# A change to a kernel

A Trainium2 kernel in Tile. Each change is traced through the code before it is run; then its result is given, and at the end why.

## The inputs

From the reference program:

~~~python
D_MODEL = 1024
BATCH = 1
SEQ = 2048
DEPTH = 1
CHUNK = 64
POOL_WIDTH = D_MODEL // 2
POOL_GROUPS = 4
POOL_GROUP_DIM = POOL_WIDTH // POOL_GROUPS
POOL_WINDOWS = (2, 4, 8, 16)
CONV_WIDTH = D_MODEL // 2
CONV_K = 31
D_FF = 4 * D_MODEL
IN_COLS = POOL_WIDTH + 2 * CONV_WIDTH + 2 * D_MODEL
EPS = 1e-6
kernel_name = "hybrid_pool_conformer_conv_gated_block"
_drawn_inputs = setup_inputs
def setup_inputs(seed: int = 0) -> dict:
    key = jax.random.key(seed)
    ks = jax.random.split(key, 20)
    L, D = DEPTH, D_MODEL
    nrm = lambda k, shape, fan_in: jax.random.normal(k, shape, jnp.float32) * (fan_in ** -0.5)
    gain = lambda k, shape: 1.0 + 0.05 * jax.random.normal(k, shape, jnp.float32)
    return {
        "x": jax.random.normal(ks[0], (BATCH, SEQ, D), jnp.float32),
        "norm_mix_pre": gain(ks[1], (L, D)),
        "w_in": nrm(ks[2], (L, D, IN_COLS), D),
        "pool_w": nrm(ks[3], (L, POOL_GROUPS, POOL_GROUP_DIM, POOL_GROUP_DIM), POOL_GROUP_DIM),
        "pool_scale": gain(ks[4], (L, POOL_WIDTH)),
        "w_pool_out": nrm(ks[5], (L, POOL_WIDTH, D), POOL_WIDTH),
        "conv_w": nrm(ks[6], (L, CONV_K, CONV_WIDTH), CONV_K),
        "conv_b": 0.02 * jax.random.normal(ks[7], (L, CONV_WIDTH), jnp.float32),
        "conv_ln_g": gain(ks[8], (L, CONV_WIDTH)),
        "conv_ln_b": 0.02 * jax.random.normal(ks[9], (L, CONV_WIDTH), jnp.float32),
        "w_conv_out": nrm(ks[10], (L, CONV_WIDTH, D), CONV_WIDTH),
        "w_o": nrm(ks[11], (L, D, D), D),
        "norm_mix_post": gain(ks[12], (L, D)),
        "norm_mlp_pre": gain(ks[13], (L, D)),
        "w_up": nrm(ks[14], (L, D, D_FF), D),
        "w_down": nrm(ks[15], (L, D_FF, D), D_FF),
        "norm_mlp_post": gain(ks[16], (L, D)),
    }
def setup_inputs(seed=0):
    import zlib
    import numpy as np
    out = dict(_drawn_inputs(seed))
    spreads = {}
    factors = {'conv_b': 3.583, 'conv_ln_b': 6.818}
    for name, (base, spread) in spreads.items():
        noise = np.random.default_rng([zlib.crc32(name.encode()), seed]).standard_normal(out[name].shape)
        drawn = base * np.exp(spread * noise) if base else spread * noise
        out[name] = __import__('jax').numpy.asarray(drawn.astype(out[name].dtype))
    for name, factor in factors.items():
        out[name] = (out[name] * factor).astype(out[name].dtype)
    return out
~~~

## The kernel

This version passes the check below. Parts that the changes do not touch are left out, as marked.

~~~python
from contextlib import ExitStack, contextmanager, nullcontext
import concourse.bass as bass
import concourse.tile as tile
from concourse import mybir
from concourse._compat import with_exitstack
from concourse.masks import make_identity
F32 = mybir.dt.float32
F32R = mybir.dt.float32r
I32 = mybir.dt.int32
AF = mybir.ActivationFunctionType
ALU = mybir.AluOpType
NOSYNC = mybir.DependencyInfo(mybir.DependencyClass.NoSync, mybir.DependencyReason.SCHED_ONLY)
P = 128
D = 1024
SEQ = 2048
T = 512
G = T // P
TB = 1024
NB = SEQ // TB
DC = D // P
CPS = DC // 2
CW = 512
CC = CW // P
TAPS = 31
DFF = 4096
SLABS = DFF // D
WINDOWS = (2, 4, 8, 16)
HALO = 16
EPS = 1e-6
AHEAD = 260
# ... lines 31 to 34 left out
C_PSC = 8
C_CB = 12
C_LG = 16
C_LB = 20
C_POST = 24
C_MPRE = 32
C_MPOST = 40
C_CNT = 48
C_CW = C_CNT + 4 * HALO
NCONST = C_CW + CC * TAPS
# ... lines 45 to 53 stand in the diff
def block_kernel(
    ctx: ExitStack,
    tc: tile.TileContext,
    xt: bass.AP,
    xm: bass.AP,
    w_in: bass.AP,
    w_pool: bass.AP,
    w_po: bass.AP,
# ... lines 62 to 67 left out
):
    nc = tc.nc
    def pool(name, bufs, stack=ctx, **kw):
        return stack.enter_context(tc.tile_pool(name=name, bufs=bufs, **kw))
    PS = dict(space=bass.MemoryType.PSUM)
    p_const = pool("const", 1)
    p_dram = pool("dram", 1, space=bass.MemoryType.DRAM)
    p_sm = pool("psm", 2)
    p_wr = pool("pwr", 4)
# ... lines 77 to 82 left out
    def nm(s):
        seq[0] += 1
        return f"{s}_{seq[0]}"
    def mk(pl, tag, dt=F32, shape=(P, TB)):
        return pl.tile(list(shape), dt, tag=tag, name=nm(tag))
    def dram(tag, shape=(P, TB), dt=F32):
        return p_dram.tile(list(shape), dt, tag=nm(tag), name=nm(tag))
    def two(ap):
        return ap.rearrange("p (c t) -> p c t", c=2)
    def per_token(ap):
        return ap.unsqueeze(1).to_broadcast([P, 2, T])
    def add(o, a, b):
        return nc.vector.tensor_tensor(o, a, b, op=ALU.add)
    def sub(o, a, b):
        return nc.vector.tensor_tensor(o, a, b, op=ALU.subtract)
    def mul(o, a, b):
        return nc.vector.tensor_tensor(o, a, b, op=ALU.mult)
    def load(o, src):
        return nc.sync.dma_start(o, src)
    def aside(o, src):
# ... lines 103 to 108 stand in the diff
        return i
    def ordered(i):
        to = marks.get(mybir.EngineType.PE)
        if to is not None:
            tc.add_manual_dep(i.ins, to.name, NOSYNC, reason="main line")
        return i
    @contextmanager
    def behind():
        traced = nc.cur_bb.bb.instructions
        last, at = traced[-1], dict(marks)
        yield
        start = next(k for k in reversed(range(len(traced))) if traced[k] is last) + 1
        for i in traced[start:]:
            to = at.get(i.engine, at.get(mybir.EngineType.PE))
# ... lines 123 to 129 left out
    nc.gpsimd.memset(inv_d, 1.0 / D)
    inv_c = p_const.tile([P, 1], F32, tag="invc", name="inv_c")
    nc.gpsimd.memset(inv_c, 1.0 / CW)
    vd = [dram("vd", (P, TAPS - 1 + SEQ)) for _ in range(CC)]
    ud = [dram("ud", (P, HALO + SEQ)) for _ in range(CC)]
    def clear_halos():
        zero = mk(p_ws, "ws")[:, : TAPS - 1]
        nc.gpsimd.memset(zero, 0.0)
        for c in range(CC):
            load(vd[c][:, : TAPS - 1], zero)
            load(ud[c][:, :HALO], zero[:, :HALO])
    sad, sbd, mad, x1d = (
        {(b, c, t): dram(tag) for b in range(NB) for c in range(CPS) for t in (0, 1)}
        for tag in ("sad", "sbd", "mad", "x1d")
    )
    yd, zd, mxd = (
        {(b, c, p): dram(tag, dt=dt) for b in range(NB) for c in range(CC) for p in parts}
        for tag, dt, parts in (("yd", F32, (0,)), ("zd", F32, (0,)), ("mxd", F32, (0,)))
    )
    fd, lod = {}, {}
    def col(i):
        return cst[:, i : i + 1]
    def split(src, pl, tag):
        hi = mk(pl, tag, F32R)
        lo = mk(pl, tag, F32R)
        nc.scalar.copy(hi, src)
        sub(lo, src, f32(hi))
        return hi, lo
    def split_w(src, n=TB, low=None):
        hi = mk(p_wh, "wh", F32R)
        lo = mk(p_wl, "wl", F32R)
        nc.scalar.copy(hi[:, :n], src[:, :n])
        if low is None:
            sub(lo[:, :n], src[:, :n], f32(hi[:, :n]))
        else:
            load(f32(lo), low)
        return hi, lo
    ahead = [AHEAD]
    def load_w(src, key):
        with tc.high_priority(offset=ahead[0]):
            raw = mk(p_wr, "wr")
            load(raw, src)
            known = kept.get((key, "low"))
            w = split_w(raw) if known is None else None
            if key is None:
                return w
        if w is None:
            with tc.high_priority(offset=260):
                w = split_w(raw, low=known)
        if known is None:
            kept[key, "low"] = dram("kept")
            later.append((kept[key, "low"], f32(w[1])))
        return w
# ... lines 183 to 192 left out
    def matmuls(ps, w, at, rhs, start=True, stop=True, main=True):
        order = passes(len(rhs))
        for n, (wp, k, xp) in enumerate(order):
            i = nc.tensor.matmul(
                ps,
                w[wp][:, (at + k) * P : (at + k + 1) * P],
                rhs[k][xp],
                start=start and n == 0,
                stop=stop and n == len(order) - 1,
                skip_group_check=True,
            )
            if main and n == 0:
                ordered(i)
        return i
    def psum(lab):
        return ps_mm.tile([P, TB], F32, tag="mm", name=nm(lab))
    def cell_rhs(cells):
        return [
            tuple(part[:, c * T : (c + 1) * T] for part in cell) for cell in cells for c in (0, 1)
        ]
    def product(ps, w, cells, start=True, stop=True):
        rhs = cell_rhs(cells)
        i = [matmuls(ps[:, q * T : (q + 1) * T], w, 4 * q, rhs, start, stop) for q in (0, 1)]
        mark(i[1])
    def weight_parts(src, key, b, keep, raw):
        s = {}
        def get(q):
            if q not in raw:
                raw[q] = mk(p_wr, "wr")
                load(raw[q], src[q])
            return raw[q]
        def minus(a, b, op=sub):
# ... lines 225 to 227 left out
        def source(i):
            if i in (1, 2, 4):
                return get({1: 0, 2: 1, 4: 3}[i])
            if (key, i, "sum") in kept and b:
                if ("s", i) not in raw:
                    raw["s", i] = mk(p_wr, "wr")
                    load(raw["s", i], kept[key, i, "sum"])
                return raw["s", i]
            if i == 7:
                return minus(get(0), get(2))
            if i in (5, 6) and 1 not in s:
                s[1] = minus(get(2), get(3), add)
            if i == 6:
                s[2] = minus(s[1], get(0))
# ... lines 242 to 244 left out
            return minus(get(1), s[2])
        def save(i, what, tile):
            kept[key, i, what] = dram("kept")
            later.append((kept[key, i, what], f32(tile)))
        def part(i):
            with tc.high_priority(offset=ahead[0]):
                for q in {1: (0,), 2: (1,), 4: (3,), 7: (0, 2), 5: (2, 3), 6: (2, 3, 0), 3: (1,)}[i]:
                    if (key, i, "sum") not in kept or not b:
# ... lines 253 to 265 stand in the diff
                if keep == "sums" and i not in (1, 2, 4):
                    save(i, "sum", t)
            return w
        return part
    def token_parts(ops, raw, pl, tag, tmp):
        def minus(a, b):
            o = mk(*tmp)
            sub(o, a, b)
# ... lines 274 to 276 left out
        def both(i, cells):
            ops[i] = []
            for j in J:
                ops[i].append(split(cells(j), pl, tag))
                yield
        t1, t2 = {}, {}
        def first(j):
# ... lines 284 to 290 left out
        yield from both(5, first)
# ... lines 292 to 295 left out
    class Parts:
# ... lines 297 to 301 left out
        def some(self, raw, n):
            self.raw = raw
            for _ in range(n):
                self.step()
        def need(self, i):
            while len(self.ops.get(i, ())) < 2:
                next(self.gen)
            return self.ops[i]
    class Octet:
        def __init__(self, src, u, b, parts, sink, lab, keep=None, raw=None):
            self.parts, self.sink, self.lab = parts, sink, lab
            self.raw = raw or {}
            self.weight = weight_parts(src[u], (lab, u), b, keep, self.raw)
            self.ps = {}
# ... lines 316 to 322 stand in the diff
            if then is not None:
                self.parts.need(then)
            acc = {1: "x", 2: "z", 6: "x", 5: "y", 7: "x", 3: "y", 4: "x"}[i]
            if i in (1, 2, 5):
                self.ps[acc] = psum(self.lab)
            ps = self.ps[acc]
            product(ps, w, cells, start=i in (1, 2, 5), stop=i in (2, 3, 4))
            flush()
            if i == 1:
                self.s1 = self.held(ps)
                if self.s2 is not None:
                    self.sink(0, 0, self.s2, self.s1)
            elif i == 2 and self.s1 is None:
                self.s2 = self.held(ps)
            elif i == 2:
                self.sink(0, 0, ps, self.s1)
            elif i == 6:
                self.s6 = self.held(ps)
            elif i == 5:
                self.s5 = self.held(ps)
            elif i == 7:
                self.sink(1, 1, ps, self.s5)
            elif i == 3:
                self.sink(0, 1, ps, self.s6)
            else:
                self.sink(1, 0, ps, None)
            bg()
    def run_octets(octets, bg):
# ... lines 351 to 357 stand in the diff
        return mk(p_sm, tag, dt, (P, 2 * G))[:, :n]
    def root_acc(st, ss, inv_n, at=0, start=None, stop=True):
        for g in range(G):
            nc.tensor.matmul(
                st[:, at + g : at + g + 1], ss[:, g * P : (g + 1) * P], inv_n,
                start=start is None or (start and g == 0), stop=stop, skip_group_check=True,
            )
    def root_psum():
        return mk(ps_rb, "rb", F32, (P, T))
# ... lines 367 to 380 left out
    def root_dve(st, q=None, mean=None):
# ... lines 382 to 385 left out
        if mean is not None:
            nc.vector.tensor_scalar(a, st, mean, EPS, op0=ALU.mult, op1=ALU.add)
        elif q is None:
            nc.vector.tensor_scalar(a, st, EPS, None, op0=ALU.add)
        else:
# ... lines 391 to 394 left out
            nc.vector.tensor_scalar(a, t2, SQ**-2, EPS, op0=ALU.mult, op1=ALU.add)
        y = sm("sy", I32)
        nc.vector.tensor_scalar(y, a.bitcast(I32), -0.5, MAGIC, op0=ALU.mult, op1=ALU.add)
        y = f32(y)
        def step(op, x, c, z, tag, o=ALU.mult):
# ... lines 400 to 410 left out
        h = step(ALU.mult, h, -0.5 * 0.375**3, a, "s2")
# ... lines 412 to 417 left out
    def spread_dve(y, tmp):
        yh, yl = small("sp", G, F32R), small("sq", G, F32R)
        nc.vector.tensor_copy(yh, y)
        sub(yl, y, f32(yh))
# ... lines 422 to 424 left out
        for i, part in enumerate((yh, yl)):
            nc.vector.tensor_tensor(
                dg[:, i * T : (i + 1) * T].rearrange("p (g q) -> p g q", g=G),
                f32(ident).unsqueeze(1).to_broadcast([P, G, P]),
                f32(part).unsqueeze(2).to_broadcast([P, G, P]),
                op=ALU.mult,
            )
        return dg
    def spread_pe(dg, w=None):
        rb = mk(ps_rb, "rb", F32, (P, T))
        if isinstance(dg, tuple):
# ... lines 436 to 442 left out
        for i in (0, 1):
            nc.tensor.matmul(
                rb, ones if w is None else w, dg[:, i * T : (i + 1) * T],
# ... lines 446 to 449 left out
        with tc.high_priority(offset=URGENT):
# ... lines 451 to 464 left out
        def add(self, src, scale=1.0):
            sq = mk(*self.tmp)
            nc.scalar.activation(sq, src, AF.Square, scale=scale)
            if self.ss is None:
                self.ss = sq
            else:
                add(self.ss, self.ss, sq)
# ... lines 472 to 483 left out
    BIG, TR = (p_big, "big"), (p_tr, "tr")
    W = HALO + TB
    def tr(dt=F32):
        return mk(*TR, dt)
# ... lines 488 to 497 left out
    def lazily(make):
        kept = {}
        def get(c, t):
            if (c, t) not in kept:
                kept[c, t] = make(c, t)
            return kept[c, t]
# ... lines 504 to 544 left out
        before = traced[-1]
# ... lines 546 to 552 left out
    def first_octet():
        raw, cells = {}, {}
        def raw_cell(c, t):
            hi, lo = mk(*BIG, F32R), mk(*BIG, F32R)
# ... lines 557 to 587 left out
        def gate_of(t, ps):
            o = scaled(t, ps)
            mark(nc.scalar.activation(o, o, AF.Sigmoid))
            return o
        def gated(t, ps, sg):
            o = scaled(t, ps)
            mul(o, o, sg)
            for i in (0, 1):
                at = TAPS - 1 + t * T
                load(vd[i][:, at : at + T], o[:, i * T : (i + 1) * T])
        LOW = {0: 1, 1: 2, 3: 4}
        with tc.high_priority(offset=URGENT), in_turn():
            load(cst, params)
            for what in ((0, 0), 0, (1, 0), (2, 0), 1, (3, 0), 2, 3) + ORDER_X[CPS:]:
                if isinstance(what, tuple):
                    load_x(0, x0, (what,))
                else:
                    raw[what] = mk(p_wr, "wr")
# ... lines 606 to 618 left out
            for c in range(CPS):
                raw_cell(c, 1)
            sqs = first_squares(1)
            for u, q in ((1, 0), (1, 1), (2, 1), (2, 0)):
                ahead_raw[u - 1][q] = mk(p_wr, "wr")
                load(ahead_raw[u - 1][q], w_in[u, q])
        b00 = block(0, 0)
        with tc.high_priority(offset=URGENT), in_turn():
            first_spread(0, y)
        b10 = block(1, 0)
        with tc.high_priority(offset=URGENT), in_turn():
# ... lines 630 to 634 left out
        with tc.high_priority(offset=URGENT), in_turn():
            first_spread(1, y)
            for _ in range(4):
# ... lines 638 to 640 left out
        with tc.high_priority(offset=URGENT), in_turn():
# ... lines 642 to 645 left out
    def first_parts(ops):
        def make(c, t):
            x = x0[c, t]
            with tc.high_priority(offset=URGENT) if t else nullcontext():
                for i in (0, 1):
                    s = slice(i * T, (i + 1) * T)
                    nc.vector.scalar_tensor_tensor(
                        x[:, s], x[:, s], col(C_PRE + 2 * c + i), r0[t], op0=ALU.mult, op1=ALU.mult
                    )
            return x
        return token_parts(ops, lazily(make), *BIG, TR)
    r_in = {}
    def in_stats(b):
        r = mk(p_ss, "r", F32, (P, W))[:, :TB]
        for t in (0, 1):
            st = yield from token_squares(b, t)
            yield 1
            def got(_, rb):
                nc.scalar.copy(r[:, t * T : (t + 1) * T], rb)
            yield from spread_steps(root_dve(st, mean=1.0 / D), TR, 4, got)
        r_in[b] = r
    def input_parts(b, ops):
        x = load_x(b, {})
        r = r_in[b]
        def make(c, t):
            gained(x[c, t], x[c, t], C_PRE, c)
            mul(two(x[c, t]), two(x[c, t]), per_token(r[:, t * T : (t + 1) * T]))
            return x[c, t]
        yield from token_parts(ops, lazily(make), *BIG, TR)
    def block_out(a, b):
# ... lines 676 to 682 stand in the diff
            sg = {}
            def sink(m, t, ps, s):
                g = block_out(ps, s)
                if m == 0:
                    sg[t] = g if s is not None else tr()
                    mark(nc.scalar.activation(sg[t], g, AF.Sigmoid))
                else:
                    sg[t, 1] = g
                if t in sg and (t, 1) in sg:
                    o = sg[t]
                    mul(o, o, sg[t, 1])
                    for i in (0, 1):
                        at = TAPS - 1 + b * TB + t * T
                        load(vd[2 * u + i][:, at : at + T], o[:, i * T : (i + 1) * T])
            return Octet(w_in, u, b, parts, sink, "glu", "sums", raw[u - 1] if not b else None)
        return [one(u) for u in ((0, 1) if b else (1,))]
    def pool_in(b, parts, raw=None):
        def sink(m, t, ps, s):
            o = block_out(ps, s)
            if o is ps:
                o = tr()
                mark(nc.scalar.copy(o, ps))
            for i in (0, 1):
                at = HALO + b * TB + t * T
                load(ud[2 * m + i][:, at : at + T], o[:, i * T : (i + 1) * T])
        return [Octet(w_in, 2, b, parts, sink, "pool", "sums", raw)]
    def gate(b, parts, at, to, lab, keep):
        def one(u):
            def sink(m, t, ps, s):
                g = block_out(ps, s)
                o = tr() if g is ps else g
                mark(nc.scalar.activation(o, g, AF.Sigmoid))
                store(to[b, u + 2 * m, t], o)
            return Octet(w_in, at + u, b, parts, sink, lab, keep)
        return [one(0), one(1)]
    sums = {}
    def conv_steps(b, groups, ahead=True):
        def get(c):
            v = window(TAPS - 1 + TB)
            load(v, vd[c][:, b * TB : b * TB + TAPS - 1 + TB])
            return v
        v = None
        for c in groups:
            if v is None:
                v = get(c)
                yield 1
            nv = None
            acc = mk(p_y, "y")
            for k in range(TAPS):
                wk = col(C_CW + c * TAPS + k)
                if k == 0:
                    nc.vector.tensor_scalar(
                        acc, v[:, :TB], wk, col(C_CB + c), op0=ALU.mult, op1=ALU.add
                    )
                else:
                    nc.vector.scalar_tensor_tensor(
                        acc, v[:, k : k + TB], wk, acc, op0=ALU.mult, op1=ALU.add
                    )
                if ahead and k == 15 and c != groups[-1]:
                    nv = get(c + 1)
                yield
            v = nv
            if c == 0:
                sums[b] = mk(p_ss, "sm")
                nc.vector.tensor_copy(sums[b], acc)
            else:
                add(sums[b], sums[b], acc)
            load(yd[b, c, 0], acc)
            yield
    def norm_steps(b, lag):
        yield 3
        sh, sl = split(sums[b], *TR)
# ... lines 755 to 757 left out
        def prefetch(c):
            y[c] = tr()
# ... lines 760 to 762 left out
        for t in (0, 1):
            s = slice(t * T, (t + 1) * T)
            rb = mk(ps_rb, "rb", F32, (P, T))
            nc.tensor.matmul(rb, ones, sh[:, s], start=True, stop=False)
            nc.tensor.matmul(rb, ones, sl[:, s], start=False, stop=True)
            nc.scalar.activation(mu[:, s], rb, AF.Copy, scale=1.0 / CW)
        yield 1
        ss = mk(p_ss, "sm")
        for c in range(CC):
            if c + 2 < CC:
                prefetch(c + 2)
            sub(y[c], y[c], mu)
            load(yd[b, c, 0], y[c])
            sq = ss if c == 0 else tr()
# ... lines 777 to 783 left out
        halves = [ss[:, t * T : (t + 1) * T] for t in (0, 1)]
        def got(t, rb):
            nc.scalar.copy(r[:, t * T : (t + 1) * T], rb)
        yield from inv_rms_steps(halves, inv_c, TR, lag, got)
# ... lines 788 to 790 left out
        for c in range(CC + 1):
            if c < CC:
                if c + 1 < CC:
                    prefetch(c + 1)
                mul(y[c], y[c], r)
                sg[c] = tr()
                nc.scalar.activation(
                    sg[c], y[c], AF.Sigmoid, scale=col(C_LG + c), bias=col(C_LB + c)
                )
                nc.scalar.activation(
                    y[c], y[c], AF.Identity, scale=col(C_LG + c), bias=col(C_LB + c)
                )
            if c:
                mul(y[c - 1], y[c - 1], sg[c - 1])
# ... lines 805 to 815 stand in the diff
            load(s, ud[g][:, b * TB : b * TB + W])
            load(u, ud[g][:, HALO + b * TB : HALO + b * TB + TB])
            return s, u
        s, u = get(0)
        yield 1
        for g in range(CC):
            w, m = WINDOWS[g], 1
            while m < w:
                lo = HALO - (w - 2 * m)
                s2 = window(W) if alone or m in (2, 8) else mk(p_ss, "r", F32, (P, W))
                add(s2[:, lo:], s[:, lo:], s[:, lo - m : W - m])
                s, m = s2, 2 * m
                yield
            if b == 0:
                mul(
                    s[:, HALO : HALO + w],
                    s[:, HALO : HALO + w],
                    cst[:, C_CNT + g * HALO : C_CNT + g * HALO + w],
                )
# ... lines 835 to 853 stand in the diff
        return hi, lo
    def parted(hi, lo):
        nc.scalar.copy(hi, f32(lo))
        sub(lo, f32(lo), f32(hi))
        return hi, lo
    def fetch(d, b):
        with tc.high_priority(offset=60):
            cells = [cell_of(d[b, c, 0], (BIG, BIG)) for c in range(CC)]
            return [parted(*c) for c in cells]
    def fetch_spread(d, b):
        homes = [BIG] * CC + [(p_ws, "ws")] * 2 + [TR] * 2
        cells = [cell_of(d[b, c, 0], (homes[c], homes[CC + c])) for c in range(CC)]
        return [parted(*c) for c in cells]
    def half(cells, t):
        return [tuple(p[:, t * T : (t + 1) * T] for p in hl) for hl in cells]
    def ahead_by_one(keys, fetch_one, n=1):
        coming = []
        for i, k in enumerate(keys):
            while len(coming) <= n and i + len(coming) < len(keys):
                coming.append(fetch_one(keys[i + len(coming)]))
            yield k, coming.pop(0)
    def branch_a(b, mixed, bg):
        def gate_of(k):
            sg = tr()
            load(sg, sad[(b, *k)])
            return sg
# ... lines 880 to 886 stand in the diff
            mark(i)
            flush()
            with tc.high_priority(offset=URGENT):
                mark(mul(sg, ps, sg))
            load(mad[b, c, t], sg)
            bg()
    def merge(b, bg, made=none):
        z = fetch(zd, b)
        merged = {}
        def gate_of(k):
            sg, ma = tr(), tr()
            with tc.high_priority(offset=100) if b else nullcontext():
# ... lines 899 to 901 left out
        keys = [(c, t) for c in range(CPS) for t in (0, 1)]
        for (c, t), (sg, ma) in ahead_by_one(keys, gate_of, 1 + b):
            if t == 0:
                w = load_w(w_co[c], ("co", c))
            ps = psum("B")
            for q in (0, 1):
                i = matmuls(ps[:, q * T : (q + 1) * T], w, CC * q, half(z, t))
            mark(i)
            flush()
            mark(mul(sg, ps, sg))
            if b:
                merged[c, t] = mk(*BIG)
                add(merged[c, t], sg, ma)
                made(merged, {(1, 1): 2, (2, 0): 1, (2, 1): 1, (3, 0): 1}.get((c, t), 0))
            else:
                add(sg, sg, ma)
                merged[c, t] = split(sg, *BIG)
            bg()
        return merged
    q2 = {}
    def out_proj(b, merged, halves, bg, made, early=none):
# ... lines 923 to 930 left out
        raw = lazily(make)
        for ts in halves:
            sq = {t: Squares(TR) for t in ts}
            for c in range(CPS):
                ws = [load_w(w_o[c % 2, 2 * (c // 2) + i], ("wo", c, i)) for i in (0, 1)]
                for t in ts:
                    ps = psum("wo")
                    for i in (0, 1):
                        for k in (0, 1):
                            i_mm = matmuls(
                                ps[:, i * T : (i + 1) * T], ws[k], 4 * i,
# ... lines 942 to 944 left out
                    mark(i_mm)
# ... lines 946 to 949 left out
                    bg()
# ... lines 951 to 956 left out
            for t in ts:
                for c in range(CPS):
                    x[c, t] = mk(*BIG)
                    aside(x[c, t], xt[b, c, t])
            def roots(ts=ts, sq=sq):
                def got(k, rb):
                    rbs[ts[k]] = rb
                with tc.high_priority(offset=URGENT):
# ... lines 965 to 973 left out
    WO = tuple((o, i) for i in ((1, 2),) for o in (0, 1) for i in (1, 2))
    WO += tuple((o, i) for i in (6, 7, 4, 5, 3) for o in (0, 1))
    def merged_parts(ops, cells):
        raw = lambda c, t: cells[c, t]
# ... lines 978 to 982 left out
        def part(i, j, x):
# ... lines 984 to 1010 left out
    def out_weights(u):
        src, s = w_o[u], {}
        def get(q):
            t = mk(p_wr, "wr")
            load(t, src[q])
            return t
# ... lines 1017 to 1033 left out
        def part(i):
# ... lines 1035 to 1038 left out
    def out_proj_2(b, cells, made):
# ... lines 1040 to 1042 left out
        ps, held = {}, {}
# ... lines 1044 to 1049 left out
        raw = lazily(make)
        def hold(key, p):
            held[key] = tr()
            mark(nc.scalar.copy(held[key], p))
        def sink(c, t, p, s):
            o[c, t] = mk(*BIG)
            if s is not None:
                with tc.high_priority(offset=300):
                    mark(add(o[c, t], p, s))
# ... lines 1059 to 1061 left out
        def fetch_x(t):
            for c in range(CPS):
                x[c, t] = mk(*BIG)
                load(x[c, t], xt[b, c, t])
        def roots(t):
            def got(_, rb):
                rbs[t] = rb
            with tc.high_priority(offset=URGENT):
# ... lines 1070 to 1076 left out
        for n, (u, i) in enumerate(WO):
# ... lines 1078 to 1080 left out
            if i in (1, 2, 5):
                ps[k] = psum("wo")
# ... lines 1083 to 1087 left out
            elif i == 2:
                sink(u, 0, p, held[u, 1])
            elif i == 4:
                sink(u + 2, 0, p, None)
            elif i == 5:
                sink(u + 2, 1, p, held[u, 7])
            else:
                sink(u, 1, p, held[u, 6])
# ... lines 1096 to 1103 left out
            with behind():
                for _ in range(STEPS.get((u, i), 0)):
# ... lines 1106 to 1109 left out
    def mlp_scale(b, buf):
        st = None
        for t in (0, 1):
            sq = Squares(buf)
            for c in range(0, CPS, 2):
                x = [mk(*buf) for _ in (0, 1)]
# ... lines 1116 to 1130 left out
        for t in (0, 1):
            q2[b, t] = q[:, t * G : (t + 1) * G]
        yield
    def mlp_up(b, parts):
        def one(u):
            f = {}
            late = (b and u >= 2) or u >= 4
# ... lines 1138 to 1144 stand in the diff
                f[m, t] = o
                def keep(i, cell, how=load):
                    fd[b, u, i] = dram("fd")
                    how(fd[b, u, i], cell)
                if (m, t) != (0, 1) or not late:
                    keep((m, t), o, store)
                if len(f) == 3 and (1, 0) not in f:
                    d = tr()
                    sub(d, f[1, 1], f[0, 1])
                    keep("t3", d)
                    if late:
                        sub(f[0, 1], f[0, 1], f[0, 0])
                        keep("t1", f[0, 1])
                    if late:
                        e = f["e"] = tr()
                        add(e, d, f[0, 0])
                        keep("t2", e)
                if late and (m, t) == (1, 0):
                    h = tr()
                    sub(h, o, f["e"])
                    keep("t4", h)
            return Octet(w_up, u, b, parts, sink, "up", "sums" if u < 2 else None)
        return [one(u) for u in range(2 * SLABS)]
    def chain_of(*gens):
        for g in gens:
            yield from g
    class Lane:
        def __init__(self, rate, *gens):
            self.rate, self.gens, self.credit, self.wait = rate, list(gens), 0, 0
        def __call__(self):
            if self.wait:
                self.wait -= 1
                return
            self.credit += self.rate
            while self.credit >= 1 and self.gens:
                self.credit -= 1
                n = next(self.gens[0], 0)
                if n == 0:
                    self.gens.pop(0)
                    self.credit += 1
                elif n:
                    self.wait, self.credit = n - 1, 0
        def empty(self):
            with behind():
                for g in self.gens:
                    drain(g)
            self.gens = []
    lanes = []
    def bg():
        with behind():
            for lane in lanes:
                lane()
    def drain(gen):
        for _ in gen:
            pass
    def empty():
        for lane in lanes:
            lane.empty()
        lanes.clear()
    def run(*octets):
        run_octets([o for group in octets for o in group], bg)
    parts = Parts(first_parts)
# ... lines 1207 to 1213 stand in the diff
        def run(i, *a):
            was(i, *a)
            if i == at:
                f()
        o.run = run
        return o
    def after_glu():
# ... lines 1221 to 1234 stand in the diff
    stats.empty()
    rest = tail.gens
    mixed = fetch(mxd, 0)
    parts = Parts(lambda ops: input_parts(1, ops))
    lanes.clear()
    branch_a(0, mixed, parts.step)
    done = set()
    def marked(gen, k):
        yield from gen
        done.add(k)
    def behind_all(gen, *ks):
        while not done.issuperset(ks):
# ... lines 1247 to 1257 stand in the diff
        [then(pooling, pi)],
        g1[0],
        g1[1],
        gate(1, parts, 5, sbd, "gb", "sums"),
# ... lines 1262 to 1272 stand in the diff
    )
    lanes.clear()
    mixed = fetched
    n = [0]
    def step():
        n[0] += 1
        if n[0] <= 3:
            with behind():
                next(chain, None)
        else:
# ... lines 1283 to 1295 stand in the diff
    p_fo = pool("pfo", 5)
    def fo(dt=F32):
        return mk(p_fo, "fo", dt)
    acc = {}
    LAST = SLABS - 1
    DOWN = (5, 6, 1, 3, 7, 4, 2)
    DOWN_LAST = (1, 6, 5, 3, 7, 4, 2)
    wsum, lows = {}, {}
    def last_weights():
        def fetch_one(k):
# ... lines 1306 to 1308 left out
            if i in (5, 7):
                got.append(fo())
# ... lines 1311 to 1314 left out
        for (o, i), got in ahead_by_one(keys, fetch_one):
# ... lines 1316 to 1319 left out
            if i == 7:
                sub(t, t, got[1])
            if i == 6:
                sub(t, s, t)
            if i == 3:
                sub(t, t, s)
            if i in (5, 6, 3, 7):
                wsum[i, o] = dram("wsum")
# ... lines 1328 to 1330 left out
            hi, lo = split(t, *TR)
            yield 1
            lows[i, o] = dram("lows")
            load(lows[i, o], f32(lo))
# ... lines 1335 to 1337 left out
    def weights_down(s):
        raw = lambda o, q: w_down[2 * s + o, q]
        held = {}
        def get(o, q):
            t = mk(p_wr, "wr")
            load(t, raw(o, q))
            return t
        def source(i, o):
            if i == 5:
                t = held[o] = mk(p_ws, "ws")
                add(t, get(o, 2), get(o, 3))
                return t
            if i == 6:
                t = held[o]
                sub(t, t, get(o, 0))
                return t
            if i == 3:
                t = held[o]
                sub(t, get(o, 1), t)
                return t
            if i == 7:
                t = mk(p_ws, "ws")
                sub(t, get(o, 0), get(o, 2))
                return t
            return get(o, {1: 0, 2: 1, 4: 3}[i])
        def part(i, o):
            with tc.high_priority(offset=AHEAD):
                if s < LAST:
                    return split_w(source(i, o))
                if (i, o) in wsum:
                    t = mk(p_wr, "wr")
# ... lines 1369 to 1371 left out
                hi, lo = mk(p_wh, "wh", F32R), mk(p_wl, "wl", F32R)
                nc.scalar.copy(hi, t)
                load(f32(lo), lows[i, o])
                return hi, lo
        return part
    def token_cells(s, i, b, home=TR, hi_home=None):
# ... lines 1378 to 1390 left out
        with tc.high_priority(offset=AHEAD):
            cells = []
            homes = [hi_home or (p_fo, "fo"), hi_home or (BIG if s == LAST else (p_fo, "fo"))]
            for j in (0, 1):
                u = 2 * s + j
                lo = mk(*home, F32R)
# ... lines 1397 to 1409 left out
                hi = mk(*homes[j], F32R)
# ... lines 1411 to 1428 left out
        for to, of in pairs:
# ... lines 1430 to 1461 left out
    class Finish:
# ... lines 1463 to 1543 left out
        def at_end(self):
            with tc.high_priority(offset=URGENT):
# ... lines 1546 to 1550 left out
                for i in (0, 1):
                    h = slice(i * T, (i + 1) * T)
                    nc.scalar.activation(sq[:, h], y[:, h], AF.Square, scale=SQ)
                    at = len(nc.cur_bb.bb.instructions)
# ... lines 1555 to 1586 left out
    FIRST = (1,)
    jobs = [(s, i, b) for s in range(LAST) for i in DOWN for b in range(NB)]
    jobs = [job for job in jobs if job not in [(0, i, 0) for i in FIRST]]
# ... lines 1590 to 1594 left out
    def filler(part):
        for i in FIRST:
            for o in (0, 1):
# ... lines 1598 to 1604 left out
                bg()
    cells = {}
    merged = Parts(lambda ops: merged_parts(ops, cells))
    def made(whole, n):
        cells.update(whole)
        for _ in range(n):
            merged.step()
    cells.update(merge(1, none, made))
    parts = Parts(lambda ops: token_parts(ops, lambda c, t: parts.raw(c, t), *BIG, TR))
    chain = out_proj_2(1, merged, parts.some)
    lanes += [Lane(1, chain)]
    filler(weights_down(0))
    octs = mlp_up(1, parts)
    then(lambda: lanes.extend([Lane(1, scales()), Lane(1, last_weights())]), octs[1])
    got = []
    for n, i in enumerate((5, 7, 3)):
        then(lambda n=n: got.append(token_cells(*jobs[n], BIG, BIG if n == 2 else None)), octs[-1], i)
    run(octs)
    empty()
    part = {}
    coming = got
    for n, (s, i, b) in enumerate(jobs):
        if s < LAST and i == DOWN[0] and b == 0:
            part = weights_down(s)
        if s == LAST and i == DOWN_LAST[0]:
            part = weights_down(s)
            if b == 0:
                lanes += [Lane(2, fin[0, 1].steps(2), fin[0, 0].steps(2))]
            else:
                lanes += [Lane(2, fin[1, 1].steps(1)), Lane(2, fin[1, 0].first_squares())]
        if s == LAST or b == 0 or (s, i) in [(0, i) for i in FIRST]:
            w = [part(i, o) for o in (0, 1)]
# ... lines 1637 to 1641 left out
        while len(coming) < (2 if s == LAST else 1) and n + 1 + len(coming) < len(jobs):
            job = jobs[n + 1 + len(coming)]
            coming.append(token_cells(*job, BIG if n < 4 else TR))
        down_product(s, i, b, w, cells)
        if s == LAST - 1 and i == 1:
            lanes.append(Lane(1, recombine(b, ((2, 1), (1, 6), (7, 1), (1, 5), (3, 1)))))
        if s == LAST - 1 and i == 7:
            lanes.append(Lane(1, recombine(b, ((4, 7), (5, 7)))))
        if (s, i, b) == (LAST - 1, DOWN[-1], 1):
            empty()
    fin[1, 0].at_end()
    empty()
def kernel(**inputs):
# ... lines 1655 to 1658 left out
    def tiles(w):
        k, m = w.shape
        return w.reshape(k // P, P, m // P, P).transpose(2, 1, 0, 3)
    def pairs(w):
        return tiles(w).reshape(4, 2, P, 4, P).transpose(0, 2, 1, 3, 4)
    def cols(w):
        return w.reshape(-1, P).T
    def octets(w, which):
# ... lines 1667 to 1671 left out
        return np.stack([np.stack(q) for q in o]).transpose(0, 1, 3, 2, 4, 5).reshape(-1, 4, P, D)
# ... lines 1673 to 1675 left out
    params = np.concatenate(
        [
# ... lines 1678 to 1685 left out
            np.broadcast_to(counts.reshape(1, -1), (P, 4 * HALO)),
            g["conv_w"].reshape(TAPS, CC, P).transpose(2, 1, 0).reshape(P, CC * TAPS),
        ],
        axis=1,
    )
    up_octs = [(4 * s + e, 4 * s + 2 + e) for s in range(SLABS) for e in (0, 1)]
    arrays = {
# ... lines 1693 to 1700 stand in the diff
        "w_down": np.concatenate([octets(w, ((0, 2), (1, 3))) for w in g["w_down"].reshape(4, D, D)]),
        "params": params,
    }
    arrays = {k: np.ascontiguousarray(a) for k, a in arrays.items()}
    nc = bacc.Bacc("TRN2", target_bir_lowering=False, num_devices=1, dynamic_dma_scratch_size=1024)
    args = [nc.dram_tensor(k, a.shape, F32, kind="ExternalInput").ap() for k, a in arrays.items()]
    args.append(nc.dram_tensor("out", (NB, CPS, 2, P, TB), F32, kind="ExternalOutput").ap())
# ... lines 1708 to 1710 left out
    y = np.asarray(r.results[0]["out"]).reshape(NB, CPS, 2, P, 2, T)
    return y.transpose(0, 2, 5, 1, 4, 3).reshape(1, SEQ, D)
~~~

## The check

Each version is built for the chip and then run in the instruction-level simulator with its race detector on. The run must end, and the outputs must be finite and agree with the reference within bounds. A version can fail by a data race, a semaphore race, a deadlock, NaN or inf, wrong values, a read of memory that it has not written, or a refusal by the build. The simulator fills memory that was never written with NaN and refuses most reads of bytes that still belong to an earlier tile. Tile gives a tile its slot at its first write; tiles of one tag take their slots in the order in which the code first writes them, while other ready work may be reordered; a deadlock over slots is found when the kernel is built.

## Change 1, to the kernel above

~~~diff
--- before.py
+++ after.py
@@ -45,9 +45,10 @@
 GLU, POOL, GA, GB = (((4, 2), (5, 3)), ((0, 1),), ((6, 8), (7, 9)), ((10, 12), (11, 13)))
 IN_OCTS = GLU + POOL + GA + GB
 START = ((0, 1), (0, 2), (1, 2), (1, 1), (0, 5), (0, 6), (0, 3), (0, 7))
-START += ((1, 5), (0, 4), (1, 6), (1, 3), (1, 7), (1, 4))
+START += ((1, 6), (0, 4), (1, 5), (1, 7), (1, 3), (1, 4))
 ORDER = (1, 2, 6, 5, 7, 3, 4)
 IDLE = (28, 7, 9)
+KN = dict(fr=1, held=0, out=100, up=0, pw=60, pl=80, tail0=1.3, tail1=3, first=1, at=0, b1=3.2, b1b=3.2, pool1=1.7, conv1=2.0, c_b=0.5, c_wo=6, c_up=1.2, c_up2=2.8, up_at=0, lagn=3, lag0=1, ahead=260, look=2, statn=1, stat_at=4, more_at=4)
 def f32(ap):
     return ap.bitcast(F32)
 @with_exitstack
@@ -103,6 +104,8 @@
         return nc.gpsimd.dma_start(o, src)
     def store(o, src):
         return nc.scalar.dma_start(o, src)
+    def urgent(k):
+        return tc.high_priority(offset=KN[k]) if KN[k] else nullcontext()
     marks = {}
     def mark(i):
         marks[i.ins.engine] = i.ins
@@ -253,13 +256,13 @@
                         get(q)
                 if (key, i, "sum") in kept and b:
                     source(i)
-            with tc.high_priority(offset=40):
+            with tc.high_priority(offset=KN['pw']):
                 t = source(i)
                 w = raw.pop(("w", i), None)
                 if w is None and not ((key, i, "low") in kept and b):
                     w = split_w(t)
             if (key, i, "low") in kept and b:
-                with tc.high_priority(offset=80):
+                with tc.high_priority(offset=KN['pl']):
                     w = split_w(t, low=kept[key, i, "low"])
             if keep and not b:
                 save(i, "low", w[1])
@@ -316,7 +319,8 @@
             self.s1 = self.s2 = None
         def held(self, ps):
             s = tr()
-            mark(nc.scalar.copy(s, ps))
+            with urgent("held"):
+                mark(nc.scalar.copy(s, ps))
             return s
         def run(self, i, then, bg):
             w, cells = self.weight(i), self.parts.need(i)
@@ -351,7 +355,7 @@
         jobs = [(octets[k], i) for k, i in START]
         jobs += [(o, i) for o in octets[2:] for i in ORDER]
         for n, (o, i) in enumerate(jobs):
-            o.run(i, jobs[min(n + (2 if n > 3 else 1), len(jobs) - 1)][1], bg)
+            o.run(i, jobs[min(n + (KN['look'] if n > 3 else 1), len(jobs) - 1)][1], bg)
             if n == 3:
                 o.raw.clear()
     def small(tag, n, dt=F32):
@@ -676,7 +680,8 @@
         if b is None:
             return a
         o = tr()
-        mark(add(o, a, b))
+        with urgent("out"):
+            mark(add(o, a, b))
         return o
     def glu(b, parts, raw=(None, None)):
         def one(u):
@@ -805,11 +810,35 @@
                 load(zd[b, c - 1, 0], y[c - 1])
             yield 1
     pw = [p_const.tile([P, CW], F32R, tag=f"pw{i}", name=f"pw{i}") for i in (0, 1)]
-    def pool_weight():
-        raw = mk(p_wr, "wr")[:, :CW]
-        load(raw, w_pool)
-        nc.scalar.copy(pw[0], raw)
-        sub(pw[1], raw, f32(pw[0]))
+    w_pp = [dram("wpp", (P, D)) for _ in range(CPS)]
+    def pool_weights():
+        raw = mk(p_wr, "wr")
+        load(raw[:, :CW], w_pool)
+        nc.scalar.copy(pw[0], raw[:, :CW])
+        sub(pw[1], raw[:, :CW], f32(pw[0]))
+        yield
+        def get(g):
+            t = mk(p_wr, "wr")
+            load(t, w_po[g])
+            return t
+        for g, t in ahead_by_one(range(CC), get):
+            hi, lo = (mk(*TR, F32R) for _ in (0, 1))
+            nc.scalar.activation(hi, t, AF.Copy, scale=col(C_PSC + g))
+            nc.vector.scalar_tensor_tensor(
+                lo, t, col(C_PSC + g), f32(hi), op0=ALU.mult, op1=ALU.subtract
+            )
+            yield 2
+            ps = psum("mix")
+            for h in (0, 1):
+                n = slice(h * T, (h + 1) * T)
+                matmuls(ps[:, n], pw, g, [(hi[:, n], lo[:, n])], main=False)
+            w = tr()
+            nc.scalar.copy(w, ps)
+            yield
+            for c in range(CPS):
+                load(w_pp[c].rearrange("p (q k m) -> p q k m", q=2, k=CC)[:, :, g],
+                     w[:, 2 * c * P : 2 * (c + 1) * P].rearrange("p (q m) -> p q m", q=2))
+            yield
     def pool_steps(b, alone):
         def get(g):
             s, u = window(W), tr()
@@ -835,19 +864,13 @@
             nc.vector.scalar_tensor_tensor(
                 u, s[:, HALO:], 1.0 / w, u, op0=ALU.mult, op1=ALU.subtract
             )
-            hl = split(u, *TR)
             if g + 1 < CC:
-                s, u = get(g + 1)
-            yield 3
-            ps = psum("mix")
-            for t in (0, 1):
-                h = slice(t * T, (t + 1) * T)
-                matmuls(ps[:, h], pw, g, [tuple(p[:, h] for p in hl)], main=False)
-            o = tr()
-            nc.scalar.activation(o, ps, AF.Copy, scale=col(C_PSC + g))
+                s, n = get(g + 1)
             yield
-            load(mxd[b, g, 0], o)
-            yield
+            load(mxd[b, g, 0], u)
+            if g + 1 < CC:
+                u = n
+            yield 1
     def cell_of(d, homes):
         hi, lo = (mk(*home, F32R) for home in homes)
         load(f32(lo), d)
@@ -880,7 +903,7 @@
         keys = [(c, t) for c in range(CPS) for t in (0, 1)]
         for (c, t), sg in ahead_by_one(keys, gate_of, 2):
             if t == 0:
-                w = load_w(w_po[c], ("po", c))
+                w = load_w(w_pp[c], ("po", c))
             ps = psum("A")
             for q in (0, 1):
                 i = matmuls(ps[:, q * T : (q + 1) * T], w, CC * q, half(mixed, t))
@@ -1138,7 +1161,8 @@
             def sink(m, t, ps, s):
                 o = tr()
                 if s is not None:
-                    mark(add(o, ps, s))
+                    with urgent("up"):
+                        mark(add(o, ps, s))
                     ps = o
                 mark(nc.scalar.activation(o, ps, AF.Relu))
                 nc.scalar.activation(o, o, AF.Square)
@@ -1207,7 +1231,8 @@
     first_octet()
     parts.need(6)
     o2, = glu(0, parts, ahead_raw[:1])
-    tail = Lane(1.9, conv_steps(0, (0,)))
+    NF = KN['first']
+    tail = Lane(KN['tail0'], conv_steps(0, tuple(range(NF))))
     stats = Lane(1, in_stats(1))
     def then(f, o, at=4):
         was = o.run
@@ -1221,14 +1246,18 @@
         ahead[0] = AHEAD
         lanes.append(tail)
     def more():
-        pool_weight()
-        tail.gens.append(chain_of(pool_steps(0, True), conv_steps(0, (1, 2, 3), False)))
-        tail.rate = 3
+        ahead[0] = AHEAD
+        lanes.append(Lane(KN['fr'], pool_weights()))
+        tail.gens.append(chain_of(pool_steps(0, True), conv_steps(0, tuple(range(NF, 4)), False)))
+        tail.rate = KN['tail1']
     pi = pool_in(0, parts, ahead_raw[1])[0]
     ahead[0] = 45
+    if not KN['at']:
+        lanes.append(tail)
+    then(lambda: lanes.append(stats), o2, KN['stat_at'])
     run(
-        [then(lambda: (after_glu(), lanes.append(stats)), o2)],
-        [then(more, pi)],
+        [then(after_glu, o2, KN['at']) if KN['at'] else o2],
+        [then(more, pi, KN['more_at'])],
         gate(0, parts, 3, sad, "ga", "lows"),
         gate(0, parts, 5, sbd, "gb", "sums"),
     )
@@ -1247,11 +1276,11 @@
             yield 1
         yield from gen
     rest = [marked(chain_of(*rest), "conv")]
-    lanes += [Lane(3.2, *rest, marked(norm_steps(0, 1), "norm"))]
+    lanes += [Lane(KN['b1'], *rest, marked(norm_steps(0, KN['lag0']), "norm"))]
     def pooling():
-        lanes[0].rate = 3.2
-        lanes.append(Lane(1.7, marked(pool_steps(1, False), "pool")))
-        lanes.append(Lane(2.0, behind_all(conv_steps(1, (0, 1, 2, 3)), "conv", "pool")))
+        lanes[0].rate = KN['b1b']
+        lanes.append(Lane(KN['pool1'], marked(pool_steps(1, False), "pool")))
+        lanes.append(Lane(KN['conv1'], behind_all(conv_steps(1, (0, 1, 2, 3)), "conv", "pool")))
     pi = pool_in(1, parts)[0]
     g1 = glu(1, parts), gate(1, parts, 3, sad, "ga", "lows")
     run(
@@ -1262,11 +1291,11 @@
     )
     conv1 = lanes.pop()
     empty()
-    conv1.rate = 0.5
+    conv1.rate = KN['c_b']
     lanes.append(conv1)
     merged = merge(0, bg)
     fetched = []
-    conv1.rate = 6
+    conv1.rate = KN['c_wo']
     parts = Parts(lambda ops: token_parts(ops, lambda c, t: parts.raw(c, t), *BIG, TR))
     chain = out_proj(
         0, merged, ((0,), (1,)), bg, parts.some, lambda: fetched.extend(fetch_spread(mxd, 1))
@@ -1283,13 +1312,13 @@
             parts.step()
     parts.need(2)
     branch_a(1, mixed, step)
-    conv1.rate = 1.2
-    conv1.gens.append(norm_steps(1, 2))
+    conv1.rate = KN['c_up']
+    conv1.gens.append(norm_steps(1, KN['lagn']))
     lanes.append(conv1)
     def faster():
-        conv1.rate = 2.8
+        conv1.rate = KN['c_up2']
     octs = mlp_up(0, parts)
-    then(faster, octs[1])
+    then(faster, octs[KN['up_at']])
     run(octs)
     empty()
     early.close()
@@ -1693,8 +1722,8 @@
         "xt": g["x"].reshape(NB, 2, T, CPS, 2, P).transpose(0, 3, 1, 5, 4, 2).reshape(NB, CPS, 2, P, TB),
         "xm": g["x"].reshape(NB, 2, G, P, D),
         "w_in": octets(g["w_in"], IN_OCTS),
-        "w_pool": g["pool_w"].transpose(1, 0, 2).reshape(P, CW),
-        "w_po": pairs(g["w_pool_out"]).reshape(4, P, D),
+        "w_pool": g["pool_w"].transpose(2, 0, 1).reshape(P, CW),
+        "w_po": g["w_pool_out"].reshape(4, P, D),
         "w_co": pairs(g["w_conv_out"]).reshape(4, P, D),
         "w_o": octets(g["w_o"], ((0, 2), (1, 3))),
         "w_up": octets(g["w_up"], up_octs),
~~~

### Trace

**1. The hunks in order.**
- Jobs (1,6) and (1,5) swap places in START, as do (1,7) and (1,3). `KN` is a dict of rates and offsets.
- `urgent` gives a priority only. `pw`, `pl`, `held`, `out`, `up` and `look` are offsets and lookahead; `look=2` is the old value.
- `pool_weight` becomes the generator `pool_weights`. It touches tags `wr` and `big`/`tr`, psum `mm`, and four new DRAM tiles `w_pp`.
- `pool_steps` no longer does the matmul and stores `u` to `mxd`. `branch_a` reads `w_pp`.
- `tail` starts before the run at rate 1.3. `more` adds a lane with `pool_weights` at rate 1. Other rates change.
- Host layouts of `w_pool` and `w_po` change.

**2. START order.** For octet 1 the sequence is now 2,1,6,5,7,3,4. Accumulator x takes 1,6,7,4 and y takes 5,3. `self.s5` must exist before 7 and `self.s6` before 3. Both hold. `ORDER` already has 6,5,7,3,4, so the products stay the same.

The `wr` tiles over those jobs, with `p_wr = pool("pwr", 4)`: octet 0 holds quarters 0 to 3. After (0,3) and (0,7), quarters 0, 1 and 2 are free. (1,6) takes three slots for 2, 3 and 0, (0,4) frees the fourth, and (1,3) takes it for quarter 1. This fits exactly.

**3. Is the folded weight right?** `transpose(2, 0, 1)` puts the output channel on partitions with columns (g, in). The matmul gives `lhsT.T @ rhs`, so `ps[in, n]` is the sum over out of `pool_w[in,out] * scale[out] * w_po[out,n]`. `hi` rounds the scaled row and `lo` is its remainder. `w_pp[c]` at (q, k=g, m) receives columns `2*c*P + q*P + m`, which is the old `pairs` layout. Scale on the output channel before `w_pool_out` is algebraically the old order. The values agree.

**4. Operands.** The rhs slices are 512 wide, one bank of fp32 each. ScalarE reads PSUM into SBUF, and the DMAs touch SBUF and DRAM only, which the Trainium skill's PSUM page requires. `nc.scalar.activation(..., scale=col(...))` takes a [P,1] operand. All legal.

**5. Does `w_pp` get written before `branch_a` reads it?** `more` fires after (1,4), the last START job, so 28 gate jobs remain, each with one `bg()`. `pool_weights` uses one call, then per g one working call, one wait (`yield 2` sets `wait` to 1), and two more: 1 + 16 = 17 calls. The writes are all traced before `lanes.clear()`.

**6. Is `mxd` complete before `fetch(mxd, 0)`?** About 18 of the 33 conv yields are done by `more` (14 calls at 1.3). The rest at 3 per call take about 5 calls, then `pool_steps` about 8 or 9. That is about 14 of 28. In the last group the store precedes `yield 1`, so all four are traced.

**7. Early `tail`.** It reads `vd[0]` only, whose tokens are written by `gated` with `u=0` in `first_octet`. No printed line between `first_octet()` and the old start of `tail` calls `clear_halos`, so moving the start crosses no such call. Where that call stands is left out.

**8. The `wr` slots during the first gate octet.** The four slots are shared by the gate's raw quarters and the new lane's tiles. With b = 0 and ORDER 1,2,6,5,7,3,4 the gate octet has:
- job 1 loads quarter 0; it is read again at 6 and 7 (`minus(get(0), get(2))`);
- job 2 loads quarter 1; it is read again at 3 (`minus(get(1), s[2])`);
- job 6 needs `s[1] = minus(get(2), get(3), add)`, so it loads quarters 2 and 3; they are read again at 7 and 4.

`get` keeps each in `raw`, so after job 6's loads all four quarters are live, which is the whole pool.

Now the lane, call by call:
- Call 1, after job 1: `raw` is loaded and consumed at once.
- Call 2, after job 2: `ahead_by_one(range(CC), get)` has n = 1, so `while len(coming) <= n` fetches t0 and t1 before its first yield. t0 is consumed by `hi` and `lo`; then `yield 2`. t1 has no reader yet.
- Call 3, after job 6: wait. Call 4, after job 5: the product for g = 0. Call 5, after job 7: the DMAs.
- Call 6, after job 3: t2 is loaded, then `hi` for g = 1 reads t1.

The first-write order on `wr` is q0, raw, q1, t0, t1, q2, q3. Slots of raw and t0 come back. Then q0, q1, t1 and q2 occupy four slots, and q3 needs a fifth.

**9. Can any of the four be released before q3 is loaded?** q0 waits for jobs 6 and 7, q1 for job 3, and q2 for the sum with q3 itself. Job 6's weight subtracts q0 from q2 + q3, so it needs q3, and job 3's weight subtracts `s[2]`, which is made from that sum, from q1. Only t1 is left.

t1 is read by `nc.scalar.activation(hi, t, ...)` at call 6, with `hi` a new `TR` tile. Ahead of it in the code, job 6 does `self.s6 = self.held(ps)`, and `held` writes `s = tr()`, the same tag. Tiles of one tag are first written in code order, so `hi` for g = 1 cannot be written before `s6`. `s6` copies the PSUM result of job 6, which needs the weight made from q2 + q3.

The cycle: q3 waits for t1's slot; t1's release waits for `hi`; `hi` waits for `s6`; `s6` waits for product 6; product 6 waits for q3. Priorities cannot break it. `behind()` plausibly adds another edge, but the end of its body is left out and the cycle does not need it.

**10. Does an unseen line release a quarter?** Lines 225 to 227 and 242 to 244 are left out. The printed `get` reloads only when `q not in raw`, and the only printed clear is `if n == 3`. The removed `pool_weight` held one `wr` tile and consumed it within the same call, so no fifth tile lived across job 6 there.

**11. Remaining rates.** Changes to `tail1`, `b1`, `pool1`, `conv1` and `c_*` keep the old numbers; `lagn`, `lag0` and `look` only move yields and lookahead. Nothing else stands out.

**12. Weighing.** The arithmetic and the layout close. The prefetched `t1` makes five live tiles in a four-slot pool, with a release that lies behind the blocked load on every schedule. The build should find this slot cycle before any value is computed. The reservation is the few left-out lines of `weight_parts`. The forecast is a deadlock.

Verdict before the run: it deadlocks (chance of passing: 25 in 100).

### Result

The version deadlocked.

~~~text
DeadlockException: Deadlock detected!
Tile wr_475_1416 (needed by I-1417, InstDMACopy from kernel.py::102) is waiting for a slot of tag 'wr' of pool 'pwr' (bufs=4); all of that tag's slots are held by wr_443_1298, wr_451_1341, wr_471_1408, wr_474_1414.
If the tiles on a line above must be live at the same time, raise bufs= for their tag or give some of them another tag.
  line 1737, in kernel: with tile.TileContext(nc) as tc:
~~~

## Trying a fix

Steps 8 and 9 found it. The holders wr_443, wr_451, wr_471 and wr_474 are q0, q1, t1 and q2; wr_475 is q3. Numbers 472 and 473 are hi and lo. The repair must keep rows of w_po out of 'wr'; smaller lookahead alone still meets four live quarters later.

~~~diff
--- before.py
+++ after.py
@@ -818,13 +818,10 @@
         sub(pw[1], raw[:, :CW], f32(pw[0]))
         yield
-        def get(g):
-            t = mk(p_wr, "wr")
-            load(t, w_po[g])
-            return t
-        for g, t in ahead_by_one(range(CC), get):
+        for g in range(CC):
             hi, lo = (mk(*TR, F32R) for _ in (0, 1))
-            nc.scalar.activation(hi, t, AF.Copy, scale=col(C_PSC + g))
+            load(f32(lo), w_po[g])
+            nc.scalar.activation(hi, f32(lo), AF.Copy, scale=col(C_PSC + g))
             nc.vector.scalar_tensor_tensor(
-                lo, t, col(C_PSC + g), f32(hi), op0=ALU.mult, op1=ALU.subtract
+                lo, f32(lo), col(C_PSC + g), f32(hi), op0=ALU.mult, op1=ALU.subtract
             )
             yield 2
~~~

The row now lands in lo and is split in place, as cell_of and parted do. The lane keeps two TR tiles per g and no wr tile beyond the first call, so the gate's four quarters fit. The 17 calls stay. The remaining risk is a cycle over TR or psum slots, whose counts are left out, or another fault in the retimed lanes that the build had not reached. Chance of passing: 69 in 100.

The patched version was refused by the build.

~~~text
DOES NOT COMPILE: [INTERNAL_ERROR] [NCC_INLA001] Unhandled exception with message: === BIR verification failed ===
Reason: Instruction output is consumed by FP32r matmult I-1492 but is not rounded to FP32r
Instruction: I-1408
Opcode: DMACopy
Instruction Source: (DMACopy: I-1408)Source Kernel "kernel:"File "kernel.py",line 102
Output index: 0
Argument AP:
Access Pattern: [[1024,128],[1,1024]]
Offset: 0
Memory Location: {tr_471_1407}@SB<0,204416>(128x4096)#Internal DebugInfo: <tr_471_1407||[128, 1024]>
[cut]
~~~

### A second try, on top of the first

The deadlock no longer shows; the first patch brought this refusal. I-1408 is the DMACopy of line 102, and its output tr_471_1407 is likely the lo that load(f32(lo), w_po[g]) fills. I-1492 reads that memory location as FP32r. The later scalar_tensor_tensor rounds all of lo, yet the message still holds the unrounded DMA write against it. cell_of loads a DRAM tile in the same way and the message does not name it; why it differs is not shown, and the message is cut. The repair loads the row into an F32 tile that no matmul reads, still outside 'wr', and writes hi and lo from it. A tr() tile does this; merge(1) already holds six TR tiles: three sg and ma pairs.

~~~diff
--- before.py
+++ after.py
@@ -819,9 +819,10 @@
         yield
         for g in range(CC):
+            t = tr()
+            load(t, w_po[g])
             hi, lo = (mk(*TR, F32R) for _ in (0, 1))
-            load(f32(lo), w_po[g])
-            nc.scalar.activation(hi, f32(lo), AF.Copy, scale=col(C_PSC + g))
+            nc.scalar.activation(hi, t, AF.Copy, scale=col(C_PSC + g))
             nc.vector.scalar_tensor_tensor(
-                lo, f32(lo), col(C_PSC + g), f32(hi), op0=ALU.mult, op1=ALU.subtract
+                lo, t, col(C_PSC + g), f32(hi), op0=ALU.mult, op1=ALU.subtract
             )
             yield 2
~~~

The DMA now fills an F32 tile, and hi and lo are written only by rounding instructions. The new risk is TR: t, hi and lo are live together, beside s6 and at most u and n of pool_steps, which makes six. The working calls fall after jobs 2, 3, 6 and 4, never while s5 and s6 are both held. A stats tile on top, or values not yet compared, could still fail it. Chance of passing: 73 in 100.

The patched version passed the check.

The patch cures the fault for the check: the lane's rows leave tag `wr`, and the build, the simulator and the values pass; the version was not run on a chip. It gives up the fetch one row ahead. The first forecast's "two TR tiles per g" omits `w = tr()`, a third. The second try's "never while s5 and s6 are both held" holds only for the calls that load a row. `hi` and `lo` stay live to the product two calls later. For g = 0 that product comes after job 5, when `s5` and `s6` are both held, and `w` is written there too. So the count of six TR tiles is not a safe bound, and the three pairs in `merge(1)` do not prove six slots, since a later fetch may wait for an earlier tile's slot. The size of `p_tr` is left out; the run shows only that the build finds no deadlock over the tag. The first try's "must" is also too strong: the message names a larger `bufs` as another way, which was not tried.

## Why change 1 failed

The message names the waiting tile and the four holders; the printed code gives the rest of the cycle. The rule is that a tile needs a free slot of its tag, and a held slot comes back only after its tile's last use. Where no other slot of the tag can come free, that last use must not wait, even through another tag's first-write order, for the blocked load. In the passing kernel `pool_weight` had one `wr` tile, read at once, with no prefetch.

On a chip. The build stops while the instructions are being ordered, so no program exists and nothing reaches a chip.

The trace in hindsight. The forecast was right, and by the true cause: steps 8 and 9 decided it. One side count is off: step 6, "About 18 of the 33 conv yields", is 17, because the first `yield 1` resets the credit: 1 plus 16 from 13 calls at 1.3; the remaining 16 then take 6 calls, not "about 5". No conclusion rests on it. Step 10 rested partly on left-out lines of `weight_parts`; the message settles that no hidden line freed a quarter in time. Step 7 left the place of `clear_halos` open; the patched version keeps the early start of `tail` and passes. Two statements in step 1 are false, and no conclusion rests on them: "Other rates change", where only the rate of `tail` differs and the others keep their old values, as step 11 says, and the tag `big`, since `pool_weights` takes its SBUF tiles, apart from the constants `pw`, from `wr` and `tr` only. No second fault of the change showed; the refusal in between came from the first patch.

To carry over. When work run between the jobs of another loop starts to prefetch tiles of that loop's tag, count the tiles live at the loop's peak against `bufs`, and check whether the prefetched tile's reader stands, in code order, behind the load that would be blocked.
